# A change to a kernel

A Trainium2 kernel in raw Bass. Each change is traced through the code before it is run; then its result is given, and at the end why.

## The inputs

From the reference program:

~~~python
D_MODEL = 1024
BATCH = 1
SEQ = 256
DEPTH = 1
DEC_BATCH = 8
DEC_SEQ = 1
PAST_LEN = 1024
PAGE_SIZE = 128
R_HEADS = 4
R_DK = 128
R_DV = 256
R_CHUNK = 128
A_HEADS = 8
A_DH = 128
MOBA_BLOCK = 256
MOBA_TOPK = 3
Q_CHUNK = 64
ROPE_THETA = 10000.0
N_GROUPS = 4
EXPERTS_PER_GROUP = 8
N_EXPERTS = N_GROUPS * EXPERTS_PER_GROUP
D_EXPERT = 256
TOP_K_INNER = 2
EPS = 1e-6
R_QK_W = R_HEADS * R_DK
R_V_W = R_HEADS * R_DV
A_W = A_HEADS * A_DH
D_IN = 2 * R_QK_W + 2 * R_V_W + 3 * A_W + 2 * D_MODEL
kernel_name = 'retention_moba_hier_moe_step'
_drawn_inputs = setup_inputs
def setup_inputs(seed: int = 0) -> dict:
    key = jax.random.key(seed)
    ks = jax.random.split(key, 20)
    n_pages = PAST_LEN // PAGE_SIZE
    n_used = DEC_BATCH * n_pages
    n_pool = (n_used * 5 + 3) // 4
    perm = jax.random.permutation(ks[0], n_pool)
    page_table = perm[:n_used].reshape(DEC_BATCH, n_pages).astype(jnp.int32)
    f32 = jnp.float32
    nrm = lambda k, shape, s: jax.random.normal(k, shape, f32) * s
    return {
        'x_prompt': nrm(ks[1], (BATCH, SEQ, D_MODEL), 1.0),
        'x_sample': nrm(ks[2], (DEC_BATCH, DEC_SEQ, D_MODEL), 1.0),
        'cache_k': nrm(ks[3], (DEPTH, n_pool, PAGE_SIZE, A_HEADS, A_DH), 1.0),
        'cache_v': nrm(ks[4], (DEPTH, n_pool, PAGE_SIZE, A_HEADS, A_DH), 1.0),
        'state_ret': nrm(ks[5], (DEPTH, DEC_BATCH, R_HEADS, R_DK, R_DV), 0.1),
        'page_table': page_table,
        'norm_mix': 1.0 + nrm(ks[6], (DEPTH, D_MODEL), 0.02),
        'w_in': nrm(ks[7], (DEPTH, D_MODEL, D_IN), D_MODEL ** -0.5),
        'w_ret_o': nrm(ks[8], (DEPTH, R_V_W, D_MODEL), R_V_W ** -0.5),
        'w_att_o': nrm(ks[9], (DEPTH, A_W, D_MODEL), A_W ** -0.5),
        'w_o': nrm(ks[10], (DEPTH, D_MODEL, D_MODEL), D_MODEL ** -0.5),
        'norm_ffn': 1.0 + nrm(ks[11], (DEPTH, D_MODEL), 0.02),
        'w_router_group': nrm(ks[12], (DEPTH, D_MODEL, N_GROUPS), D_MODEL ** -0.5),
        'b_router_group': nrm(ks[13], (DEPTH, N_GROUPS), 0.01),
        'w_router_expert': nrm(ks[14], (DEPTH, D_MODEL, N_GROUPS, EXPERTS_PER_GROUP), D_MODEL ** -0.5),
        'b_router_expert': nrm(ks[15], (DEPTH, N_GROUPS, EXPERTS_PER_GROUP), 0.01),
        'w_gate': nrm(ks[16], (DEPTH, N_EXPERTS, D_MODEL, D_EXPERT), D_MODEL ** -0.5),
        'w_up': nrm(ks[17], (DEPTH, N_EXPERTS, D_MODEL, D_EXPERT), D_MODEL ** -0.5),
        'w_down': nrm(ks[18], (DEPTH, N_EXPERTS, D_EXPERT, D_MODEL), D_EXPERT ** -0.5),
        'norm_final': 1.0 + nrm(ks[19], (D_MODEL,), 0.02),
    }
def setup_inputs(seed=0):
    import zlib
    import numpy as np
    out = dict(_drawn_inputs(seed))
    spreads = {}
    factors = {'b_router_group': 8.0, 'b_router_expert': 5.99, 'norm_final': 2.826}
    for name, (base, spread) in spreads.items():
        noise = np.random.default_rng([zlib.crc32(name.encode()), seed]).standard_normal(out[name].shape)
        drawn = base * np.exp(spread * noise) if base else spread * noise
        out[name] = __import__('jax').numpy.asarray(drawn.astype(out[name].dtype))
    for name, factor in factors.items():
        out[name] = (out[name] * factor).astype(out[name].dtype)
    return out
~~~

## The kernel

This version passes the check below. Parts that the changes do not touch are left out, as marked.

~~~python
from contextlib import ExitStack
import numpy as np
import concourse.bass as bass
from concourse import mybir
from concourse.alu_op_type import AluOpType as ALU
ACT = mybir.ActivationFunctionType
AX = mybir.AxisListType
F32 = mybir.dt.float32
I32 = mybir.dt.int32
P = 128
DM = 1024
KT = DM // P
S = 256
NB = 8
T = S + NB
RH, RDV = 4, 256
AH, DH = 8, 128
PAST = 1024
NPG = PAST // P
NPOOL = 80
G, EPG = 4, 8
NE = G * EPG
DE = 256
# ... lines 24 to 44 stand in the diff
    _at += _w
CW = _at
def shape_constants():
    c = np.zeros((P, CW), np.float32)
    def put(name, value, rows=P):
        a, b = COL[name]
        c[:rows, a:b] = np.asarray(value, np.float32).reshape(-1, b - a)
# ... lines 52 to 60 left out
    put("rdec", np.tile(np.exp(ld[:, None] * (i + 1)).reshape(1, -1), (P, 1)))
    put("kdec", np.exp(ld[None, :] * (P - 1 - i)[:, None]))
    inv = (np.float32(10000.0) ** (-np.arange(64, dtype=np.float32) / np.float32(64))).astype(np.float32)
    pos = np.concatenate([np.arange(S), np.full(NB, PAST)]).astype(np.float32)
    ang = (pos[None, :] * np.concatenate([inv, inv])[:, None]).astype(np.float32)
    sign = np.where(i < 64, -1, 1)[:, None]
    put("rope", np.concatenate([np.cos(ang), sign * np.sin(ang)], 1))
# ... lines 68 to 74 stand in the diff
    n, m = np.meshgrid(np.arange(4), np.arange(4), indexing="ij")
    put("before", np.tile((m < n).reshape(1, -1), (P, 1)))
    put("after", np.tile((m > n).reshape(1, -1), (P, 1)))
    put("spread", np.repeat(np.eye(NB), AH, 1), NB)
    return c
LD = [float(np.log(1.0 - 2.0 ** (-5.0 - h))) for h in range(RH)]
RING = 6
UC = 256
N_IN = 8192 // UC
# ... lines 84 to 88 left out
def unit_order():
    order = [("in", n) for n in range(N_IN)]
# ... lines 91 to 93 left out
    order = [u for u in order if u != ("ret_o", 3)] + [("ret_o", 3)]
    order += [("att_o", j) for j in range(N_O)] + [("w_o", j) for j in range(N_O)]
    return order
UNITS = unit_order()
# ... lines 98 to 125 left out
def build(nc, x_prompt, x_sample, cache_k, cache_v, state_ret, page_table, norm_mix, w_in, w_ret_o, w_att_o,
# ... lines 127 to 129 left out
    with ctx:
        def sb(name, shape, dt=F32):
            return ctx.enter_context(nc.sbuf_tensor(name, shape, dt))
        def pb(name, shape):
            return ctx.enter_context(nc.psum_tensor(name, shape, F32))
        def sem(name):
# ... lines 136 to 142 stand in the diff
        kpage = [kall[:, DM * i:DM * (i + 1)] for i in range(KRING)]
        cst = sb("cst", [P, CW])
        gain = sb("gain", [P, DM])
        gT = sb("gT", [P, KT])
        fT = sb("fT", [P, KT])
        fcol = sb("fcol", [P, KT])
        rows_a, rows_b = sb("rows_a", [P, DM]), sb("rows_b", [P, DM])
        xs = sb("xs", [P, 3, DM])
# ... lines 151 to 172 left out
        st = sb("st", [P, 16])
# ... lines 174 to 200 left out
        dcol = zr[0:64, 1700:1764]
        sm64 = zr[0:64, 1800:1900]
# ... lines 203 to 209 stand in the diff
        gate_up_w += [headT[:, :, 0:2048], zflat[:, 0:4096].rearrange("p (a c) -> p a c", a=2)]
        down_w = [None, None, zflat[:, 4096:6144], hT[:, :, :].rearrange("p a b -> p (a b)")[:, 0:2048],
                  scr[:, 0:2048], qb_all[:, :, :].rearrange("p a b -> p (a b)"), cst[:, COL["causal"][0]:COL["causal"][0] + 2048]]
        for i in range(2):
# ... lines 214 to 220 stand in the diff
        pickT = zt
        h2n = (gain, rows_a, rows_b)
        fbuf = [ring[i][:, 0:DM] for i in range(4)]
# ... lines 224 to 231 stand in the diff
        def small(rows, *dims):
            w = int(np.prod(dims))
            ap = rt[0:rows, r_at[0]:r_at[0] + w]
            r_at[0] += w
            if len(dims) == 2:
                ap = ap.rearrange("p (a b) -> p a b", a=dims[0])
            if len(dims) == 3:
                ap = ap.rearrange("p (a b c) -> p a b c", a=dims[0], b=dims[1])
            return ap
        lg, tex1, wide, wide2 = small(P, 3, G + NE), small(P, 3, G + 1), small(P, 3, NE), small(P, 3, NE)
        gtmp, ghot = small(P, 3, G), small(P, 3, G)
        gmx, m1, m2, best, gsum, wsum = (small(P, 3) for _ in range(6))
# ... lines 244 to 253 stand in the diff
        zps = [pb(f"zps{i}", [P, 512]) for i in range(2)]
        nps = [pb(f"nps{i}", [P, 512]) for i in range(2)]
        bps = pb("bps", [P, 1024])
        mps = pb("mps", [P, 1024])
        accs = [bps, mps]
        def cc(name, rows=P):
            a, b = COL[name]
            return cst[0:rows, a:b]
        ident, ones, upper = cc("ident"), cc("ones"), cc("upper")
        (s_x, s_const, s_tab, s_router_in) = map(sem, ("x_in", "const_in", "page_table_in", "router_in"))
        s_ident, s_gT, s_wre, h_sq, h_rs, h_row = map(sem, ("ident_in", "gain_column_in", "router_expert_in", "h_square", "h_rsqrt", "h_root_row"))
# ... lines 265 to 271 left out
        rope_done, pchain = map(sem, ("rope_done", "pool_chain"))
        q_out, v_out = map(sem, ("q_rows_out", "v_rows_out"))
        qb_in = [sem(f"qb_in{i}") for i in range(2)]
        vb_in = [[sem(f"vb_in{i}{c}") for c in range(2)] for i in range(2)]
        out_done = sem("out_done")
        a_S, a_P, a_PT, a_PTc, a_O, a_Oc, a_mx, a_ex = map(sem, (
            "a_S", "a_P", "a_PT", "a_PTc", "a_O", "a_Oc", "a_mx", "a_ex"))
        r_B, r_Bc, r_Bs, r_qd, r_C, r_fin, r_N, r_X, r_Xc, r_silu, r_st = map(sem, (
            "r_B", "r_Bc", "r_Bs", "r_qd", "r_C", "r_fin", "r_N", "r_X", "r_Xc", "r_silu", "r_st"))
        r_root = sem("r_root")
        d_S, d_O, d_mul, d_N, d_X, d_Xc, d_qm = map(sem, (
            "d_S", "d_O", "d_mul", "d_N", "d_X", "d_Xc", "d_qm"))
        st_in = [sem(f"st_in{i}") for i in range(3)]
# ... lines 285 to 298 stand in the diff
        gu_in = [sem(f"gate_up_in{i}") for i in range(SETS)]
        d_in = [sem(f"down_in{i}") for i in range(SETS)]
        o_w, d_last, past_wait = map(sem, ("o_w", "down_last", "past_wait"))
        o_x = [sem(f"o_x{t}") for t in range(3)]
        f_sq, f_gained, f_root, e_selx = map(sem, ("final_square", "final_gained", "final_root", "e_selx"))
        fgain = sem("fgain")
        block = ctx.enter_context(nc.Block())
        @block.sync
        def _(sp):
# ... lines 308 to 311 left out
            def slot_free(n):
                if n < RING:
                    return
                kind, j = UNITS[n - RING]
# ... lines 316 to 396 left out
            sp.wait_ge(z_ready, 2 * (N_IN + 3 * N_O))
# ... lines 398 to 404 stand in the diff
                down_in(e % SETS, e)
            downs = SETS
            for e in range(SETS, NE):
                sp.wait_ge(e_GU, e + 1 - SETS)
# ... lines 409 to 439 left out
        def _(pool):
            link_n = [0]
            def link(ins):
                link_n[0] += 1
                ins.then_inc(pchain, 1)
                pool.wait_ge(pchain, link_n[0])
            def rotate(i):
                m = ROTATED[i]
                a, _ = COL["rope"]
                pool.wait_ge(zt_done, m + 1)
# ... lines 450 to 457 stand in the diff
                rotate(i)
# ... lines 459 to 497 left out
                    state_in(b + 1)
# ... lines 499 to 525 stand in the diff
            pool.tensor_tensor(fbuf[1][0:NB, :], xs[0:NB, 2, :], gain[0:NB, :], ALU.mult).then_inc(f_gained, 1)
            pool.wait_ge(out_done, 16 * 6)
            for i in range(3):
                pool.wait_ge(st_out[i], 16 * len(range(i, NB, 3)))
        @block.scalar
        def _(act):
            act.dma_start(gT[:, :], norm_mix.rearrange("o (p k) -> p (o k)", k=KT)).then_inc(s_gT, 16)
            act.dma_start(cst[:, 0:2 * P], consts[:, 0:2 * P]).then_inc(s_ident, 16)
            act.dma_start(cst[:, 2 * P:CW], consts[:, 2 * P:CW]).then_inc(s_const, 16)
            def load_x():
                for t in range(2):
                    act.dma_start(xs[:, t, :], x_prompt[0, P * t:P * (t + 1), :]).then_inc(s_x, 16)
                act.dma_start(xs[0:NB, 2, :], x_sample.rearrange("b s d -> (b s) d")).then_inc(s_x, 16)
            chain = [0]
            def link(ins):
                chain[0] += 1
                ins.then_inc(acts, 1)
                act.wait_ge(acts, chain[0])
            def copy(out, in_):
                return act.activation(out, in_, ACT.Copy)
# ... lines 546 to 628 left out
            for m in range(2 * N_IN):
# ... lines 630 to 648 left out
                if m + 1 in SAMPLE_AT:
                    b = SAMPLE_AT.index(m + 1)
                    act.wait_ge(st_in[b % 3], 16 * (b // 3 + 1))
                    for h in range(RH):
                        act.activation(stt[b % 3][:, h, :], stt[b % 3][:, h, :], ACT.Copy,
                                       scale=float(np.exp(LD[h]))).then_inc(d_mul, 1)
# ... lines 655 to 671 left out
            for k in range(8):
# ... lines 673 to 677 left out
                copy(zt[m % 2][:, :], zps[m % 2][:, 0:T]).then_inc(zt_done, 1)
                if k == 6:
                    act.wait_ge(n_done, 2 * (N_ROWS + 6))
                    for t in (0, 2):
                        act.activation(h2n[t][0:ROWS[t], 0:768], xs[0:ROWS[t], t, 0:768], ACT.Square,
# ... lines 683 to 692 stand in the diff
                act.wait_ge(e_GU, n)
                act.activation(hid[par], nps[par][:, 0:64], ACT.Silu).then_inc(e_sg, 1)
            def h_copy(par, q, i, n, used):
# ... lines 696 to 698 left out
                copy(acT[q % 2][:, 64 * i:64 * (i + 1)], nps[par][:, 256:256 + FB * CAP]).then_inc(e_Hc, 1)
            def y_copy(bank, rows, half, n):
                act.wait_ge(e_D, n)
                copy(ysb[rows, 512 * half:512 * (half + 1)], bank[rows, :]).then_inc(e_Dc, 1)
# ... lines 703 to 716 left out
            with act.If(extra > 0):
                with act.Fori(0, XT) as j:
# ... lines 719 to 724 left out
                    act.wait_ge(e_Sc, j * 2 + (2 * NQUAD + 2))
                    act.sem_inc(past_wait, 1)
            act.wait_ge(t_exp, 1)
            def square(t):
                act.wait_ge(e_C, t + 1)
                act.activation((fbuf[0], ring[5][:, 0:DM])[t], accs[t][:, :], ACT.Square,
                               accum_out=st[:, 12 + t:13 + t]).then_inc(f_sq, 1)
            square(0)
            act.wait_ge(e_Sc, 2 * NQUAD)
            act.activation(fsq, xs[0:NB, 2, :], ACT.Square, accum_out=st[0:NB, 14:15]).then_inc(f_sq, 1)
            square(1)
            act.wait_ge(f_root, 1)
            act.activation(fbuf[2], xs[:, 0, :], ACT.Copy, scale=st[:, 9:10]).then_inc(o_x[0], 1)
            act.wait_ge(f_gained, 1)
            act.activation(fsam, fbuf[1][0:NB, :], ACT.Copy, scale=st[0:NB, 11:12]).then_inc(o_x[2], 1)
            act.wait_ge(o_x[2], 1)
            act.dma_start(y_sample.rearrange("b s d -> (b s) d"), fsam).then_inc(o_w, 16)
            act.wait_ge(o_w, 48)
            act.wait_ge(r_st, 16 * RH)
        @block.tensor
        def _(pe):
# ... lines 746 to 985 left out
            pe.wait_ge(t_oh, 1)
# ... lines 987 to 1022 stand in the diff
                w = gate_up_w[b].rearrange("p a (k f) -> p a k f", k=KT)
                for k in range(KT):
# ... lines 1025 to 1031 stand in the diff
                pe.wait_ge(e_ac, n)
                pe.sem_inc(past_wait, 1)
                for h in range(2):
                    at = slice(64 * h, 64 * (h + 1))
                    mm = pe.matmul(nps[par][at, 256:256 + 64], hid[par][at, :], ident[at, at], start=True, stop=True,
                                   tile_position=(64 * h, 64 * h))
# ... lines 1038 to 1049 left out
            def pick_turn(q, rows, n, x_copied):
                pe.wait_ge(e_pick, n)
                pe.wait_ge(e_Tc, x_copied)
                pe.sem_inc(past_wait, 1)
                for t, r in enumerate(ROWS):
                    mm = tr(zps[0][0:rows, P * t:P * t + r], pick[q % 2][0:r, t, 0:rows], r)
                mm.then_inc(e_pickT, 1)
            def add_rows(t, q, half, rows):
                return pe.matmul(accs[t][:, 512 * half:512 * (half + 1)], pickT[q % 2][0:rows, P * t:P * (t + 1)],
                                 ysb[0:rows, 512 * half:512 * (half + 1)], start=False, stop=True, skip_group_check=True)
            def sample_rows(bank, q, half, rows):
                pe.matmul(bank[0:NB, :], pickT[q % 2][0:rows, S:T], ysb[0:rows, 512 * half:512 * (half + 1)],
                          start=True, stop=True).then_inc(e_S, 1)
            y_n, s_n = [0], [0]
            def quad_half(q, half):
                pe.wait_ge(e_pickTc, q + 1)
                pe.wait_ge(e_Dc, 2 * q + half + 1)
                for t in range(2):
                    add_rows(t, q, half, P)
                pe.wait_ge(e_Dc, y_n[0])
                if s_n[0]:
                    pe.wait_ge(e_Sc, s_n[0])
# ... lines 1072 to 1086 stand in the diff
                    pe.wait_ge(d_last, 64)
                if y_n[0] and not last:
                    pe.wait_ge(e_Dc, y_n[0])
                if s_n[0]:
                    pe.wait_ge(e_Sc, s_n[0])
# ... lines 1092 to 1115 stand in the diff
            quad_down(q, 0)
            quad_down(q, 1)
            pe.wait_ge(e_pickTc, NQUAD)
            pe.wait_ge(e_Dc, 2 * NQUAD - 1)
            sample_rows(zps[1], q, 0, P)
            add_rows(0, q, 0, P)
            pe.wait_ge(e_Dc, 2 * NQUAD)
# ... lines 1123 to 1126 left out
            pe.wait_ge(t_exp, 1)
            extra = pe.value_load(texp_i[0:1, XT:XT + 1], min_val=0, max_val=XT)
# ... lines 1129 to 1138 stand in the diff
                                pe.wait_ge(e_Dc, j * 4 + (2 * a + 2 * NQUAD + 1))
                            down(zps[1], 0, [(a, j * 16 + 16 * (-(-NE // SETS) + 1))], half, j * 2 + (a + NE + 1))
                        pe.wait_ge(e_pickTc, j * 2 + (a + NQUAD + 1))
                        pe.wait_ge(e_Dc, j * 4 + (2 * a + 2 * NQUAD + 2))
                        pe.sem_inc(past_wait, 1)
# ... lines 1144 to 1150 left out
        def _(v):
            chain = [0]
            def link(ins):
                chain[0] += 1
                ins.then_inc(dve, 1)
                v.wait_ge(dve, chain[0])
# ... lines 1157 to 1184 left out
            def page(p):
# ... lines 1186 to 1189 left out
                for h in range(AH):
                    kh = kpage[p % KRING][:, P * h:P * (h + 1)]
                    ins = v.tensor_tensor_reduce(kh, kh, qb[b % 2][:, P * h:P * (h + 1)], 1.0, 0.0, ALU.mult, ALU.add,
# ... lines 1193 to 1316 left out
            v.tensor_tensor(w1, w1, cc("before", 64), ALU.mult)
            link(v.tensor_tensor(w2, w2, cc("after", 64), ALU.mult))
# ... lines 1319 to 1337 left out
            link(v.tensor_scalar(dcol, cc("ident", 64)[:, 0:64], sm64[:, 7:8], None, ALU.mult))
# ... lines 1339 to 1379 left out
            for t, r in enumerate(ROWS):
                ins = v.tensor_tensor_reduce(junkx[0:r, 256 * t:256 * (t + 1)], xs[0:r, t, 768:1024], xs[0:r, t, 768:1024],
# ... lines 1382 to 1390 left out
            for t, r in enumerate(ROWS):
                ins = v.scalar_tensor_tensor(out=lg[0:r, t, :], in0=bps[0:r, 512 + 64 * t:512 + 64 * t + G + NE],
                                             scalar=st[0:r, 9 + t:10 + t], in1=brt[0:r, :], op0=ALU.mult, op1=ALU.add)
            link(ins)
            def first_max(vals, w, mx, diff, tmp, hot):
                shape = [P, 3, w]
                order = cc("order")[:, 0:w].unsqueeze(1).to_broadcast(shape)
# ... lines 1398 to 1409 left out
            first_max(el, NE, m2, wide, wide2, oh2)
            link(v.tensor_tensor(oh, oh1, oh2, ALU.add))
# ... lines 1412 to 1440 stand in the diff
                link(v.reciprocal(gsum, gsum))
                link(v.tensor_scalar(wsum, tex1[:, :, G], 1.0, None, ALU.add))
                link(v.reciprocal(wsum, wsum))
                link(v.tensor_tensor(wk[:, 0, :], wsum, gsum, ALU.mult))
                link(v.tensor_tensor(wk[:, 1, :], wk[:, 0, :], tex1[:, :, G], ALU.mult))
                shape = [P, 3, NE]
                v.tensor_copy(posE, mps[:, 0:3 * NE].rearrange("p (t e) -> p t e", t=3))
                v.tensor_tensor(wide, oh1, wk[:, 0, :].unsqueeze(2).to_broadcast(shape), ALU.mult)
                link(v.tensor_tensor(wide2, oh2, wk[:, 1, :].unsqueeze(2).to_broadcast(shape), ALU.mult))
                link(v.tensor_tensor(wE, wide, wide2, ALU.add))
            def tile_counts():
                v.wait_ge(t_pos, 2)
# ... lines 1453 to 1457 left out
                v.sem_inc(t_lhs, 1)
            def tile_tables():
# ... lines 1460 to 1465 stand in the diff
                                     cc("edge").unsqueeze(1).to_broadcast([P, 6, EDGES]), ALU.is_gt))
                link(v.tensor_reduce(full6, edge6, AX.X, ALU.add))
# ... lines 1468 to 1471 left out
                link(v.tensor_tensor(xB, cc("tile").unsqueeze(1).to_broadcast([P, 6, XT]),
                                     tile6.unsqueeze(2).to_broadcast([P, 6, XT]), ALU.is_equal))
# ... lines 1474 to 1484 stand in the diff
                    link(v.tensor_scalar(xt2[:, 0:NE - 1], xbase[0:1, 1:NE], j + 0.5, None, ALU.is_lt))
# ... lines 1486 to 1525 stand in the diff
                    tile_counts()
                for (q, half), at in ADD_AT.items():
                    if at == e:
# ... lines 1529 to 1536 stand in the diff
            sample_add(nps[1], 1, 2 * NQUAD)
# ... lines 1538 to 1550 stand in the diff
                        sample_add((zps, nps)[half][1], half, j * 2 + (2 * NQUAD + half + 1))
                    v.wait_ge(e_C, j + 3)
                    v.wait_ge(e_Sc, j * 2 + (2 * NQUAD + 2))
                    v.sem_inc(past_wait, 1)
            v.wait_ge(e_Sc, 2 * NQUAD)
            v.wait_ge(fgain, 16)
            v.wait_ge(f_sq, 1)
            link(v.tensor_tensor(xs[:, 0, :], accs[0][:, :], gain[:, :], ALU.mult))
            v.wait_ge(f_sq, 3)
# ... lines 1560 to 1581 left out
    for i, shape in enumerate(_OUT):
# ... lines 1583 to 1586 left out
~~~

## The check

Each version is built for the chip and then run in the instruction-level simulator with its race detector on. The run must end, and the outputs must be finite and agree with the reference within bounds. A version can fail by a data race, a semaphore race, a deadlock, NaN or inf, wrong values, a read of memory that it has not written, or a refusal by the build. The simulator fills memory that was never written with NaN and refuses most reads of bytes that still belong to an earlier tile.

## Change 1, to the kernel above

~~~diff
--- before.py
+++ after.py
@@ -24,21 +24,19 @@
 FB = DE // P
 CAP = 32
 TILES = P // CAP
-NPAIR = NE // 2
+HK = KT // 2
 NQUAD = NE // 4
 ADD_AT = {(q, half): 4 * q + 6 + half + 2 * (q == 0) for q in range(NQUAD - 1) for half in range(2)}
 EDGES = (T - 1) // CAP
 XT = (2 * T) // (CAP + 1)
-NT = NE + XT
 BIG = 1.0e30
-NOWHERE = 4096
 SETS = 7
 EPS = 1e-6
 TOPK = 3
 ROWS = (P, P, NB)
 _WIDTHS = [("ident", P), ("ones", P), ("upper", P), ("causal", 3 * P), ("rmask", RH * P), ("rdec", RH * P),
            ("kdec", RH), ("rope", 2 * T), ("diag", NB * NB), ("own", AH), ("spread", NB * AH), ("edge", EDGES), ("slot", CAP),
-           ("order", NE), ("val", 6), ("tile", XT), ("before", 16), ("after", 16)]
+           ("order", NE), ("tile", XT), ("before", 16), ("after", 16)]
 COL, _at = {}, 0
 for _n, _w in _WIDTHS:
     COL[_n] = (_at, _at + _w)
@@ -68,7 +66,6 @@
     put("edge", np.tile(CAP * np.arange(1, EDGES + 1) - 0.5, (P, 1)))
     put("slot", np.tile(np.arange(CAP), (P, 1)))
     put("order", np.tile(64 - np.arange(NE), (P, 1)))
-    put("val", i[:, None] + np.array([[T * k + P * t - NOWHERE for k in range(2) for t in range(3)]]))
     put("tile", np.tile(np.arange(XT), (P, 1)))
     put("diag", np.tile(np.eye(NB).reshape(1, -1), (P, 1)))
     put("own", np.tile(np.eye(AH), (NB, 1)), NB * AH)
@@ -136,7 +133,6 @@
             return ctx.enter_context(nc.semaphore(name))
         q_rows = nc.dram_tensor("q_rows", [NB, DM], F32, kind="Internal").ap()
         v_rows = nc.dram_tensor("v_rows", [NB, DM], F32, kind="Internal").ap()
-        h2_rows = nc.dram_tensor("h2_rows", [T, DM], F32, kind="Internal").ap()
         ring_all = sb("ring_all", [P, RING, 2048])
         ring = [ring_all[:, i, :] for i in range(RING)]
         kall = sb("kall", [P, KRING * DM])
@@ -203,7 +199,6 @@
         mtmp = [qb[0][:, T * i:T * (i + 1)] for i in range(2)]
         rt = zr[:, 4096:6144]
         v_soon = [kall[:, 0:2048], kall[:, 2048:4096], zdec_all[:, 0:2048], zdec_all[:, 2048:4096]]
-        xg = [rows_b[2 * CAP * i:2 * CAP * (i + 1), :] for i in range(2)]
         ysb = rows_a
         scores_f = scores[:, :, :].rearrange("p a b -> p (a b)")
         gate_up_w = [None, None] + [w.rearrange("p (a c) -> p a c", a=2) for w in (kall[:, 0:4096], zdec_all[:, :], zr[:, 0:4096])]
@@ -214,7 +209,8 @@
             g = (U_MOE + 3 * i) % RING
             gate_up_w[i] = ring_all[:, g:g + 2, :]
             down_w[i] = ring[(g + 2) % RING]
-        xgT = [gain[:, 512 * i:512 * (i + 1)] for i in range(2)]
+        xgT = [buf[:, :].rearrange("p (k s) -> p k s", k=KT) for buf in (gain, rows_b)]
+        chosen = sb("chosen", [P, 3, P])
         acT = [scores_f[:, 256 * i:256 * (i + 1)] for i in range(2)]
         hid = [qdT[:, 64 * i:64 * (i + 1)] for i in range(2)]
         pick = [t[:, :].rearrange("p (t c) -> p t c", t=3) for t in (sm, pT)]
@@ -224,8 +220,6 @@
         fsam, fsq = ring[4][0:NB, 0:DM], ring[4][0:NB, DM:2 * DM]
         qrow, krow = zdec[:, 0:DM], zdec[:, DM:2 * DM]
         gst = sb("gst", [P, 2, 24])
-        tidx_i = sb("tidx_i", [P, NT], I32)
-        tcol = sb("tcol", [P, 2], I32)
         texp_i = sb("texp_i", [1, XT + 1], I32)
         wk = sb("wk", [P, 2, 3])
         r_at = [0]
@@ -244,10 +238,9 @@
         oh12, oh, prod = small(P, 6, NE), small(P, 3, NE), small(P, 6, NE)
         oh1, oh2 = oh12[:, 0:3, :], oh12[:, 3:6, :]
         pos6, base6, tile6, full6, slot6, edge6 = small(P, 6), small(P, 6), small(P, 6), small(P, 6), small(P, 6), small(P, 6, EDGES)
-        onA, onB, xB = small(P, 6, CAP), small(P, 6, NE), small(P, 6, XT)
-        xA = onA
-        posE, wE, xBw, selx = small(P, 3, NE), small(P, 3, NE), small(P, 6, XT), prod
-        dest, wrap, xbase = small(P, NT), small(P, NT), small(P, NE)
+        xA, xB, xBw, xBr = small(P, 6, CAP), small(P, 6, XT), small(P, 6, XT), small(P, 6, XT)
+        posE, wE, rE, selx = small(P, 3, NE), small(P, 3, NE), small(P, 3, NE), prod
+        xbase = small(P, NE)
         xcnt, xtmp, xcnt_b = small(NE, 1), small(NE, 1), small(NE, P)
         xcum, xt2, xexp = small(1, NE), small(1, NE), small(1, XT + 1)
         assert r_at[0] <= 2048
@@ -285,14 +278,12 @@
         st_out = [sem(f"st_out{i}") for i in range(3)]
         f_S, f_mx, f_ex, f_P, f_PT, f_PTc, f_att, f_new, f_nT = map(sem, (
             "f_S", "f_mx", "f_ex", "f_P", "f_PT", "f_PTc", "f_att", "f_new", "f_nT"))
-        m_done, h2_out, pw_zero, f_vo, f_own = map(sem, ("m_done", "h2_out", "pw_zero", "f_vo", "f_own"))
+        m_done, pw_zero, f_vo, f_own = map(sem, ("m_done", "pw_zero", "f_vo", "f_own"))
         x_T, x_Tc, y_T, wr_done, l_T, l_Tc, t_log, h2_root = map(sem, (
             "x_T", "x_T_copied", "y_T", "router_scaled", "logits_T", "logits_T_copied", "t_log", "h2_root"))
-        y_sq, t_oh, t_pos, t_lhs, t_idx, t_e2 = map(sem, (
-            "y_square", "t_oh", "t_pos", "t_lhs", "t_idx", "t_e2"))
-        t_exp, t_tabs = map(sem, (
-            "t_exp", "t_tabs"))
-        x_in2 = [sem(f"xg_in{i}") for i in range(2)]
+        y_sq, t_oh, t_pos, t_lhs, t_read, t_e2, t_exp = map(sem, (
+            "y_square", "t_oh", "t_pos", "t_lhs", "t_read", "t_e2", "t_exp"))
+        e_chosen = sem("e_chosen")
         e_T, e_Tc, e_GU, e_sg, e_ac, e_H, e_Hc, e_D, e_Dc = map(sem, (
             "e_T", "e_Tc", "e_GU", "e_sg", "e_ac", "e_H", "e_Hc", "e_D", "e_Dc"))
         e_pick, e_pickT, e_pickTc, e_S, e_Sc, e_C = map(sem, ("e_pick", "e_pickT", "e_pickTc", "e_S", "e_Sc", "e_C"))
@@ -398,7 +389,7 @@
             down_in(3, 3)
             sp.wait_ge(l_T, 1)
             down_in(4, 4)
-            sp.wait_ge(h2_out, 48)
+            sp.wait_ge(h2_root, 1)
             down_in(5, 5)
             def next_down(e):
                 sp.wait_ge(e_D, 2 * ((e - SETS) // 4 + 1))
@@ -450,8 +441,6 @@
                 pool.tensor_tensor(zt[m % 2][:, :], zt[m % 2][:, :], cst[:, a:a + T], ALU.mult)
                 link(pool.tensor_tensor(zs[m % 2], zs[m % 2], cst[:, a + T:a + 2 * T], ALU.mult))
                 pool.tensor_tensor(turned[i], zt[m % 2][:, :], zs[m % 2], ALU.add).then_inc(rope_done, 1)
-            for lo, hi in ((0, 584), (648, DM)):
-                link(pool.memset(rows_b[:, lo:hi], 0.0))
             pool.dma_start(wr[:, :, G:G + NE], w_re[0].rearrange("(k p) g e -> p k (g e)", p=P)).then_inc(s_wre, 16)
             pool.wait_ge(s_const, 16)
             for i in range(18):
@@ -499,27 +488,9 @@
             state_out(NB - 1)
             pool.wait_ge(r_X, RH)
             pool.memset(pw, 0.0).then_inc(pw_zero, 1)
-            pool.wait_ge(h2_out, 48)
-            pool.wait_ge(t_idx, 1)
-            def gather(par, rows, col):
-                pool.indirect_dma_start(out=rows, out_offset=None, in_=h2_rows,
-                                        in_offset=bass.IndirectOffsetOnAxis(ap=col, axis=0),
-                                        bounds_check=T - 1, oob_is_err=False).then_inc(x_in2[par], 16)
-            for p in range(NPAIR):
-                if p >= 2:
-                    pool.wait_ge(e_T, p - 1)
-                gather(p % 2, xg[p % 2], tidx_i[0:2 * CAP, p:p + 1])
-            base = link_n[0]
             pool.wait_ge(t_exp, 1)
             extra = pool.value_load(texp_i[0:1, XT:XT + 1], min_val=0, max_val=XT)
-            pool.wait_ge(t_idx, 2)
             with pool.If(extra > 0):
-                with pool.Fori(0, XT) as j:
-                    pool.wait_ge(e_T, j + NPAIR)
-                    pool.tensor_copy(tcol[:, 0:1], tidx_i[:, bass.ds(j + NE, 1)]).then_inc(pchain, 1)
-                    pool.wait_ge(pchain, j + (base + 1))
-                    pool.sem_inc(past_wait, 1)
-                    gather(0, xg[0][0:CAP, :], tcol[0:CAP, 0:1])
                 pool.wait_ge(e_Sc, 2 * NQUAD + 2 * XT)
             pool.wait_ge(e_Sc, 2 * NQUAD)
             pool.wait_ge(fgain, 16)
@@ -683,10 +654,6 @@
                                        accum_out=st[0:ROWS[t], 6 + t:7 + t]).then_inc(y_sq, 1)
             act.wait_ge(l_T, 1)
             copy(lgs[:, :], bps[0:G + NE, 0:T]).then_inc(l_Tc, 1)
-            act.wait_ge(h2_root, 1)
-            for t, r in enumerate(ROWS):
-                link(act.activation(h2n[t][0:r, :], xs[0:r, t, :], ACT.Copy, scale=st[0:r, 9 + t:10 + t]))
-                act.dma_start(h2_rows[P * t:P * t + r, :], h2n[t][0:r, :]).then_inc(h2_out, 16)
             act.wait_ge(t_lhs, 1)
             act.activation(tex1, tex1, ACT.Exp).then_inc(t_e2, 1)
             def silu(par, n):
@@ -987,36 +954,24 @@
             pe.matmul(mps[:, 0:3 * NE], upper, oh, start=True, stop=False, skip_group_check=True)
             pe.matmul(mps[:, NE:3 * NE], ones, oh[:, 0:1, :].to_broadcast([P, 2, NE]), start=False, stop=False, skip_group_check=True)
             pe.matmul(mps[:, 2 * NE:3 * NE], ones, oh[:, 1, :], start=False, stop=True, skip_group_check=True).then_inc(t_pos, 1)
-            def row_table(out, a, b):
-                for q in range(6):
-                    r = ROWS[q % 3]
-                    for c in range(TILES):
-                        mm = pe.matmul(out[CAP * c:CAP * (c + 1), :], a[0:r, q, :], b[0:r, q, :], start=(q == 0), stop=(q == 5),
-                                       tile_position=(0, CAP * c), skip_group_check=True)
-                mm.then_inc(t_tabs, 1)
-            pe.wait_ge(t_lhs, 2)
-            row_table(bps[:, 768:768 + NE], onA, onB)
+            def chosen_rows(out, k, slots):
+                for t, r in enumerate(ROWS):
+                    mm = pe.matmul(out, xs[0:r, t, k:DM:KT], chosen[0:r, t, 0:slots], start=(t == 0), stop=(t == 2))
+                return mm
+            def quad_x(bank, q, half):
+                pe.wait_ge(e_chosen, q + 1)
+                for k in range(HK):
+                    mm = chosen_rows(bank[:, P * k:P * (k + 1)], HK * half + k, P)
+                mm.then_inc(e_T, 1)
+            for half in range(2):
+                quad_x(zps[half], 0, half)
             for t, r in enumerate(ROWS):
                 mm = pe.matmul(mps[0:NE, 512:513], oh[0:r, t, :], ones[0:r, 0:1], start=(t == 0), stop=(t == 2))
             mm.then_inc(t_pos, 1)
             def tile_base():
-                pe.wait_ge(t_lhs, 3)
+                pe.wait_ge(t_lhs, 2)
                 pe.matmul(mps[:, 640:640 + NE], xcnt_b, upper[0:NE, 0:NE], start=True, stop=True)
                 pe.matmul(mps[:, 704:705], xcnt_b, ones[0:NE, 0:1], start=True, stop=True).then_inc(t_pos, 1)
-            def tile_rows():
-                pe.wait_ge(t_lhs, 4)
-                row_table(bps[:, 768:768 + XT], xA, xB)
-            def x_tr(par, x_value, copied, picked, rows):
-                if copied is not None:
-                    pe.wait_ge(e_Tc, copied)
-                if picked is not None:
-                    pe.wait_ge(e_pickTc, picked)
-                pe.wait_ge(x_in2[par], x_value)
-                pe.sem_inc(past_wait, 1)
-                for k in range(KT):
-                    at = slice(2 * CAP * par, 2 * CAP * par + rows)
-                    mm = pe.transpose(zps[0][:, 2 * CAP * k:2 * CAP * k + rows], xg[par][0:rows, k:DM:KT], ident[at, at])
-                mm.then_inc(e_T, 1)
             def gate_up(par, x, b, x_copied, landed):
                 pe.wait_ge(e_Tc, x_copied)
                 pe.wait_ge(gu_in[b], landed)
@@ -1025,7 +980,7 @@
                     for q in range(TILES):
                         f = P * (q % 2) + 64 * (q // 2)
                         mm = pe.matmul(nps[par][CAP * q:CAP * (q + 1), 0:P].rearrange("p (a f) -> p a f", a=2),
-                                       x[:, 2 * CAP * k:2 * CAP * k + CAP], w[:, :, k, f:f + 64], start=(k == 0), stop=(k == KT - 1),
+                                       x[:, k, :], w[:, :, k, f:f + 64], start=(k == 0), stop=(k == KT - 1),
                                        tile_position=(0, CAP * q), skip_group_check=True)
                 mm.then_inc(e_GU, 1)
             def h_tr(par, n):
@@ -1072,15 +1027,18 @@
                 sample_rows(zps[1], q, half, P)
                 s_n[0] += 1
             def residual_in():
-                pe.wait_ge(t_idx, 2)
+                pe.wait_ge(t_read, 1)
                 for t in range(2):
                     for half in range(2):
                         pe.matmul(accs[t][:, 512 * half:512 * (half + 1)], ident, xs[:, t, 512 * half:512 * (half + 1)],
                                   start=True, stop=True, skip_group_check=True)
-            def pair_x(p):
-                x_tr(p % 2, 16 * (p // 2 + 1), p if p >= 1 else None, (p - 1) // 2 if p >= 3 else None, 2 * CAP)
+            def next_quad_x(q, half):
+                pe.wait_ge(e_Tc, 2 * q + half)
+                if q >= 2 or half == 1:
+                    pe.wait_ge(e_pickTc, q - 1 + half)
+                quad_x(zps[0], q, half)
             def expert_gate_up(e):
-                gate_up(e % 2, xgT[e // 2 % 2][:, CAP * (e % 2):], e % SETS, e // 2 + 1, 32 * (e // SETS + 1))
+                gate_up(e % 2, xgT[e // 4 % 2][:, :, CAP * (e % 4):CAP * (e % 4 + 1)], e % SETS, 2 * (e // 4 + 1), 32 * (e // SETS + 1))
             def quad_down(q, half):
                 last = q == NQUAD - 1 and half == 1
                 if last:
@@ -1092,24 +1050,20 @@
                 down(nps[0] if last else zps[1], q, [(e % SETS, 16 * (e // SETS + 1)) for e in range(4 * q, 4 * q + 4)],
                      half, 4 * q + 4)
                 y_n[0] += 1
-            pe.wait_ge(t_idx, 1)
-            pair_x(0)
             for e in range(NE):
                 expert_gate_up(e)
-                if e % 2 == 0 and e // 2 + 1 < NPAIR:
-                    pair_x(e // 2 + 1)
+                if e % 2 == 1 and e // 4 + 1 < NQUAD:
+                    next_quad_x(e // 4 + 1, e % 4 // 2)
                 if e >= 5 and e % 4 in (1, 2):
                     quad_down(e // 4 - 1, e % 4 - 1)
                 h_tr(e % 2, e + 1)
                 if e % 4 == 2:
-                    pick_turn(e // 4, P, e // 4 + 1, min(e // 2 + 2, NPAIR))
+                    pick_turn(e // 4, P, e // 4 + 1, min(2 * (e // 4) + 3, 2 * NQUAD))
                 for (q, half), at in ADD_AT.items():
                     if at == e:
                         quad_half(q, half)
                 if e == 2:
                     tile_base()
-                if e == 4:
-                    tile_rows()
                 if e == 7:
                     residual_in()
             q = NQUAD - 1
@@ -1129,10 +1083,16 @@
             with pe.If(extra > 0):
                 with pe.Fori(0, XT // 2) as j:
                     for a in range(2):
-                        x_tr(0, j * 32 + 16 * (a + NPAIR // 2 + 1), j * 2 + (a + NPAIR), j * 2 + (a + NQUAD), CAP)
-                        gate_up(0, xgT[0], a, j * 2 + (a + NPAIR + 1), j * 32 + 32 * (-(-NE // SETS) + 1))
+                        pe.wait_ge(e_Tc, j * 2 + (a + 2 * NQUAD))
+                        pe.wait_ge(e_pickTc, j * 2 + (a + NQUAD))
+                        pe.wait_ge(e_chosen, j * 2 + (a + NQUAD + 1))
+                        pe.sem_inc(past_wait, 1)
+                        for k in range(KT):
+                            mm = chosen_rows(zps[0][:, CAP * k:CAP * (k + 1)], k, CAP)
+                        mm.then_inc(e_T, 1)
+                        gate_up(0, xgT[0][:, :, 0:CAP], a, j * 2 + (a + 2 * NQUAD + 1), j * 32 + 32 * (-(-NE // SETS) + 1))
                         h_tr(0, j * 2 + (a + NE + 1))
-                        pick_turn(0, CAP, j * 2 + (a + NQUAD + 1), j * 2 + (a + NPAIR + 1))
+                        pick_turn(0, CAP, j * 2 + (a + NQUAD + 1), j * 2 + (a + 2 * NQUAD + 1))
                         pe.wait_ge(e_Sc, j * 4 + (2 * a + 2 * NQUAD))
                         for half in range(2):
                             if half:
@@ -1412,29 +1372,20 @@
             v.sem_inc(t_oh, 1)
             link(v.tensor_tensor(tex1[:, :, G], m2, m1, ALU.subtract))
             v.sem_inc(t_lhs, 1)
-            link(v.tensor_tensor(onB, oh12, cc("val").unsqueeze(2).to_broadcast([P, 6, NE]), ALU.mult))
+            link(v.tensor_tensor(rE, oh, st[:, 9:12].unsqueeze(2).to_broadcast([P, 3, NE]), ALU.mult))
+            def at_slots(out, q, pos):
+                shape = [P, 3, 4, CAP]
+                return v.tensor_tensor(out, cc("slot").unsqueeze(1).unsqueeze(1).to_broadcast(shape),
+                                       pos[:, :, 4 * q:4 * (q + 1)].unsqueeze(3).to_broadcast(shape), ALU.is_equal)
+            def choose(q, pos):
+                if q >= 1:
+                    v.wait_ge(e_T, 2 * q)
+                out = chosen[:, :, :].rearrange("p t (e c) -> p t e c", e=4)
+                link(at_slots(out, q, pos))
+                v.tensor_tensor(out, out, rE[:, :, 4 * q:4 * (q + 1)].unsqueeze(3).to_broadcast([P, 3, 4, CAP]),
+                                ALU.mult).then_inc(e_chosen, 1)
             v.wait_ge(t_pos, 1)
-            pos = mps[:, 0:3 * NE].rearrange("p (t e) -> p t e", t=3)
-            for k in range(2):
-                ins = v.tensor_tensor(prod[:, 3 * k:3 * k + 3, :], oh12[:, 3 * k:3 * k + 3, :], pos, ALU.mult)
-            link(ins)
-            link(v.tensor_reduce(pos6, prod, AX.X, ALU.add))
-            link(v.tensor_tensor(onA, cc("slot").unsqueeze(1).to_broadcast([P, 6, CAP]),
-                                 pos6.unsqueeze(2).to_broadcast([P, 6, CAP]), ALU.is_equal))
-            v.sem_inc(t_lhs, 1)
-            def rows_from(table, rows, lo, hi):
-                d, w = dest[rows, lo:hi], wrap[rows, lo:hi]
-                link(v.tensor_scalar(d, table, float(NOWHERE), None, ALU.add))
-                return d, w
-            v.wait_ge(t_tabs, 1)
-            d, w = rows_from(bps[0:2 * CAP, 768:768 + NE], slice(0, 2 * CAP), 0, NE)
-            link(v.tensor_scalar(w, d, T - 0.5, -float(T), ALU.is_gt, ALU.mult))
-            for i in range(2):
-                at = slice(CAP * i, CAP * (i + 1))
-                ins = v.tensor_tensor(tidx_i[at, 0:NPAIR], w[at, i:NE:2], d[at, i:NE:2], ALU.add)
-            link(ins)
-            v.sem_inc(t_idx, 1)
-            d, w = rows_from(bps[:, 768:768 + NE], slice(0, P), 0, NE)
+            choose(0, mps[:, 0:3 * NE].rearrange("p (t e) -> p t e", t=3))
             def token_weights():
                 v.wait_ge(t_e2, 1)
                 link(v.tensor_reduce(gsum, tex1[:, :, 0:G], AX.X, ALU.add))
@@ -1460,6 +1411,11 @@
                 v.wait_ge(t_pos, 3)
                 link(v.tensor_copy(xbase, mps[:, 640:640 + NE]))
                 link(v.tensor_copy(xexp[:, XT:XT + 1], mps[0:1, 704:705]))
+                v.sem_inc(t_read, 1)
+                for k in range(2):
+                    ins = v.tensor_tensor(prod[:, 3 * k:3 * k + 3, :], oh12[:, 3 * k:3 * k + 3, :], posE, ALU.mult)
+                link(ins)
+                link(v.tensor_reduce(pos6, prod, AX.X, ALU.add))
                 link(v.tensor_tensor(prod, oh12, xbase.unsqueeze(1).to_broadcast([P, 6, NE]), ALU.mult))
                 link(v.tensor_reduce(base6, prod, AX.X, ALU.add))
                 link(v.tensor_tensor(edge6, pos6.unsqueeze(2).to_broadcast([P, 6, EDGES]),
@@ -1474,11 +1430,11 @@
                 for k in range(2):
                     ins = v.tensor_tensor(xBw[:, 3 * k:3 * k + 3, :], xB[:, 3 * k:3 * k + 3, :],
                                           wk[:, k, :].unsqueeze(2).to_broadcast([P, 3, XT]), ALU.mult)
+                    ins = v.tensor_tensor(xBr[:, 3 * k:3 * k + 3, :], xB[:, 3 * k:3 * k + 3, :],
+                                          st[:, 9:12].unsqueeze(2).to_broadcast([P, 3, XT]), ALU.mult)
                 link(ins)
-                link(v.tensor_tensor(xB, xB, cc("val").unsqueeze(2).to_broadcast([P, 6, XT]), ALU.mult))
                 link(v.tensor_tensor(xA, cc("slot").unsqueeze(1).to_broadcast([P, 6, CAP]),
                                      slot6.unsqueeze(2).to_broadcast([P, 6, CAP]), ALU.is_equal))
-                v.sem_inc(t_lhs, 1)
             def tile_experts():
                 link(v.memset(st[:, 14:15], 1.0))
                 for j in range(XT):
@@ -1486,40 +1442,37 @@
                     link(v.tensor_reduce(xexp[:, j:j + 1], xt2[:, 0:NE - 1], AX.X, ALU.add))
                 link(v.tensor_copy(texp_i[:, :], xexp))
                 v.sem_inc(t_exp, 1)
-            def tile_rows():
-                v.wait_ge(t_tabs, 2)
-                d, w = rows_from(bps[:, 768:768 + XT], slice(0, P), NE, NT)
-                link(v.tensor_scalar(w, d, T - 0.5, -float(T), ALU.is_gt, ALU.mult))
-                link(v.tensor_tensor(tidx_i[:, NE:NT], w, d, ALU.add))
-                v.sem_inc(t_idx, 1)
-            def x_copy(par, n, rows):
+            def x_copy(out, bank, ks, n):
                 v.wait_ge(e_T, n)
-                v.tensor_tensor(xgT[par].rearrange("p (k s) -> p k s", k=KT)[:, :, 0:rows],
-                                zps[0][:, :].rearrange("p (k s) -> p k s", k=KT)[:, :, 0:rows],
-                                fT[:, :].unsqueeze(2).to_broadcast([P, KT, rows]), ALU.mult).then_inc(e_Tc, 1)
+                shape = [P, ks.stop - ks.start, out.shape[-1]]
+                v.tensor_tensor(out[:, ks, :], bank.rearrange("p (k s) -> p k s", k=shape[1]),
+                                fT[:, ks].unsqueeze(2).to_broadcast(shape), ALU.mult).then_inc(e_Tc, 1)
+            def quad_x_copy(bank, q, half):
+                x_copy(xgT[q % 2], bank[:, :], slice(HK * half, HK * (half + 1)), 2 * q + half + 1)
             def hidden(par, n):
                 v.wait_ge(e_sg, n)
                 v.tensor_tensor(hid[par], hid[par], nps[par][:, 64:128], ALU.mult).then_inc(e_ac, 1)
             def pick_rows(q):
                 if q >= 2:
                     v.wait_ge(e_pickT, q - 1)
-                shape = [P, 3, 4, CAP]
                 out = pick[q % 2].rearrange("p t (e c) -> p t e c", e=4)
-                slots = cc("slot").unsqueeze(1).unsqueeze(1).to_broadcast(shape)
-                of = slice(4 * q, 4 * (q + 1))
-                link(v.tensor_tensor(out, slots, posE[:, :, of].unsqueeze(3).to_broadcast(shape), ALU.is_equal))
-                v.tensor_tensor(out, out, wE[:, :, of].unsqueeze(3).to_broadcast(shape), ALU.mult).then_inc(e_pick, 1)
+                link(at_slots(out, q, posE))
+                v.tensor_tensor(out, out, wE[:, :, 4 * q:4 * (q + 1)].unsqueeze(3).to_broadcast([P, 3, 4, CAP]),
+                                ALU.mult).then_inc(e_pick, 1)
             def sample_add(bank, half, n):
                 v.wait_ge(e_S, n)
                 at = xs[0:NB, 2, 512 * half:512 * (half + 1)]
                 v.tensor_tensor(at, at, bank[0:NB, :], ALU.add).then_inc(e_Sc, 1)
-            x_copy(0, 1, 2 * CAP)
+            for half in range(2):
+                quad_x_copy(zps[half], 0, half)
+            token_weights()
             for e in range(NE):
                 hidden(e % 2, e + 1)
-                if e % 2 == 0 and e // 2 + 1 < NPAIR:
-                    x_copy((e // 2 + 1) % 2, e // 2 + 2, 2 * CAP)
-                if e == 0:
-                    token_weights()
+                if e // 4 + 1 < NQUAD:
+                    if e % 4 == 0:
+                        choose(e // 4 + 1, posE)
+                    if e % 2 == 1:
+                        quad_x_copy(zps[0], e // 4 + 1, e % 4 // 2)
                 if e % 4 == 1:
                     pick_rows(e // 4)
                 if e == 1:
@@ -1529,8 +1482,6 @@
                         sample_add(zps[1], half, 2 * q + half + 1)
                 if e == 3:
                     tile_tables()
-                if e == 5:
-                    tile_rows()
                 if e == 9:
                     tile_experts()
             sample_add(zps[1], 0, 2 * NQUAD - 1)
@@ -1538,13 +1489,19 @@
             extra = v.value_load(texp_i[0:1, XT:XT + 1], min_val=0, max_val=XT)
             with v.If(extra > 0):
                 with v.Fori(0, XT) as j:
-                    x_copy(0, j + (NPAIR + 1), CAP)
+                    shape = [P, 6, CAP]
+                    v.wait_ge(e_T, j + 2 * NQUAD)
+                    v.sem_inc(past_wait, 1)
+                    v.tensor_tensor(selx, xA, xBr[:, :, bass.ds(j, 1)].to_broadcast(shape), ALU.mult).then_inc(e_selx, 1)
+                    v.wait_ge(e_selx, j * 2 + 1)
+                    v.sem_inc(past_wait, 1)
+                    v.tensor_tensor(chosen[:, :, 0:CAP], selx[:, 0:3, :], selx[:, 3:6, :], ALU.add).then_inc(e_chosen, 1)
+                    x_copy(xgT[0][:, :, 0:CAP], zps[0][:, 0:KT * CAP], slice(0, KT), j + (2 * NQUAD + 1))
                     hidden(0, j + (NE + 1))
                     v.wait_ge(e_pickT, j + NQUAD)
                     v.sem_inc(past_wait, 1)
-                    shape = [P, 6, CAP]
                     v.tensor_tensor(selx, xA, xBw[:, :, bass.ds(j, 1)].to_broadcast(shape), ALU.mult).then_inc(e_selx, 1)
-                    v.wait_ge(e_selx, j + 1)
+                    v.wait_ge(e_selx, j * 2 + 2)
                     v.sem_inc(past_wait, 1)
                     v.tensor_tensor(pick[0][:, :, 0:CAP], selx[:, 0:3, :], selx[:, 3:6, :], ALU.add).then_inc(e_pick, 1)
                     for half in range(2):
~~~

### Trace

Step 1. Hunks in the diff's order.
- Constants: `HK` = 4 in, `NPAIR`, `NT`, `NOWHERE` out; `val` leaves the table.
- DRAM `h2_rows` removed.
- `xg` removed. `xgT` becomes two full buffers, `gain` and `rows_b`, viewed [P, 8, 128]. New `chosen` [P, 3, 128].
- `tidx_i`, `tcol` removed. Small tables: `xA`, `xB`, `xBw`, `xBr`, `rE`.
- Semaphores: `h2_out`, `t_idx`, `t_tabs`, `x_in2` out; `t_read`, `e_chosen` in.
- sync: `down_in(5, 5)` waits on `h2_root`.
- gpsimd: memset of `rows_b` and both gathers removed.
- scalar: the scaled copy of `xs` and its store to `h2_rows` removed.
- tensor: `chosen_rows`, `quad_x`, `next_quad_x` read `xs` and write zps; `row_table`, `x_tr`, `tile_rows` removed.
- vector: `choose`, `at_slots`, `quad_x_copy`, `rE`, `xBr`; the extra loop is rewritten.

Step 2. Space. The `small` sum: 315 (`lg`, `tex1`, `wide`, `wide2`) + 24 + 18 = 357; + 480 (`oh12`, `oh`, `prod`) = 837; + 30 + 48 = 915; + 192 + 3·96 = 1395; + 288 = 1683; + 32 = 1715; + 130 = 1845; + 32 + 32 + 17 = 1926. `assert r_at[0] <= 2048` holds. `chosen` adds 1536 bytes per partition against about 224 removed. The SBUF total cannot be formed, and the growth is small.

Step 3. Layout of the product. `xs[0:r, t, k:DM:KT]` as stationary is [r, 128], and `chosen[0:r, t, 0:128]` moves 128 columns. Output partition i is feature 8i+k, column s is a slot, as `fT[:, ks]` expects. Four k of 128 columns fill 512 fp32, one bank. Each k opens and closes its group (t=0 start, t=2 stop) before the next start. The Trainium skill's PSUM page says a start clears bits and not data, so the finished groups keep their values. The scale comes from `rE` = `oh` · `st[:, 9:12]`, and equality with the slot picks the row. The arithmetic matches the former scaled row, provided `xs` still holds what it held.

Step 4. Is `st[8:128, 11]` written before `rE` reads it? The root's lines are left out, as is whatever fills `lg` there. The matmul reads only `chosen[0:r, ...]`, so such rows cannot reach the product. Whether the read itself is of written bytes stays unseen.

Step 5. Quad 0. DVE runs `choose(0, mps...)` after `t_pos` 1, giving `e_chosen` 1. PE fills zps[0] and zps[1], giving `e_T` 1 and 2. DVE copies both, giving `e_Tc` 2. `gate_up` of e=0..3 waits `e_Tc` 2. `token_weights` waits `t_e2`, which ACT gives after `t_lhs` 1, already incremented. No cycle.

Step 6. Quad 1. DVE at e=0: `choose(1)` waits `e_T` 2, so the overwrite of `chosen` follows quad 0's reads; `e_chosen` 2. PE at e=1: `next_quad_x(1, 0)` waits `e_Tc` 2 and `e_chosen` 2, giving `e_T` 3. DVE at e=1 copies, `e_Tc` 3. PE at e=2: `pick_turn` waits `e_Tc` min(3, 16) = 3. PE at e=3: half 1 waits `e_Tc` 3 and `e_pickTc` 1. DVE copies at e=3, `e_Tc` 4, which e=4 waits for. Last quad: q=7 is filled at e=25 and 27, `e_T` 16, and e=28 waits `e_Tc` 16. The counts agree.

Step 7. `xgT[q % 2]` reuse. Quad 2's copy at DVE e=5 waits `e_T` 5, given by PE after gate_up of e=5, so the quad 0 reads of `gain` are over. That closes this buffer.

Step 8. `t_lhs`: 1 after `tex1`, 2 in `tile_counts`, and `tile_base` waits 2. `t_read` is incremented after `xbase` and `xexp` leave mps, and `residual_in` at e=7 waits for it; `posE` was copied from mps earlier in DVE order. Residual writes over bps and mps are covered.

Step 9. Who else writes `xs` now that it is read through all 32 experts? Formerly the rows went to `h2_rows` once, before any expert. `sample_add` does `v.tensor_tensor(at, at, bank[0:NB, :], ALU.add)` with `at = xs[0:NB, 2, 512 * half:...]`. By `ADD_AT`, (0, 0) is at e = 0+6+0+2 = 8, (0, 1) at 9, (1, 0) at 10. PE reads `xs[0:8, 2, k:DM:KT]`, which spans both halves, for quad 3 at e=9 and 11, up to quad 7 at e=25 and 27. The bytes overlap.

Step 10. Is anything ordering the first such pair? DVE at e=8: `hidden`, `choose(3, posE)` giving `e_chosen` 4, then `sample_add(zps[1], 0, 1)`, which waits `e_S` 1, writes `xs` and gives `e_Sc` 1. PE at e=8: `quad_half(0, 0)` ends in `sample_rows`, whose increment is `e_S` 1; `s_n[0]` is 0, so it takes no `e_Sc` wait. PE at e=9: `expert_gate_up(9)` waits `e_Tc` 2·3 = 6 (DVE e=7) and `gu_in[2]` 64. Then `next_quad_x(3, 0)` waits `e_Tc` 6, `e_pickTc` 2 and `e_chosen` 4. All of these come before the DVE's `xs` write. The first `e_Sc` wait is in `quad_down(1, 0)`, called after `next_quad_x` at e=9. So the DVE write of `xs[0:8, 2, 0:512]` and the PE reads of those elements are both released by e=8 events and nothing orders them.

Step 11. Could an unseen load line order them through `gu_in[2]`? Expert 9 reuses the set that expert 2 freed, and its load would have to wait on `e_Sc`; no printed line suggests that. Even with an order, at e=11, and in all later quads, sample rows routed to the first quads hold x plus those quads' expert outputs.

Step 12. The extra loop. `e_selx` runs 2j+1, 2j+2. `e_chosen` j+9 matches PE's `j * 2 + (a + NQUAD + 1)`. `e_T` waits are j+16 then j+17, and `e_Tc` agrees. It reads `xs` after the sample adds too, so there a sample row can hold x plus its own expert outputs, scaled by the root of the old x.

Step 13. Weighing. The counters, slots and banks hold. The lost snapshot `h2_rows` leaves PE reading `xs` sample rows while DVE accumulates into them, first at e=8/9 with no ordering wait. The race exists on every schedule and should be reported before any comparison of values; wrong values rank second, an unwritten `st` row third. Forecast: a data race on `xs[0:8, 2, :]`.

Verdict before the run: it fails with a data race (chance of passing: 4 in 100).

### Result

The version failed with a data race.

~~~text
RaceCondition: Single-core race (core 0)
READ(xs) without proper synchronization with prior op WRITE(xs) which is DVE instruction #1443, but this READ is only synchronized with DVE instructions through #1442.
Prior Instruction I-8402 : DVE TensorTensor wait:S[e_S]>=1 out=[dt.float32@xs_set+2048:[[3072, 8], [1, 512]]] in=[dt.float32@xs_set+2048:[[3072, 8], [1, 512]], dt.float32@zps1_set:[[512, 8], [1, 512]]] op=AluOpType.add  update:S[e_Sc]++1
Current Instruction I-5389 :  PE Matmult out=[dt.float32@zps0_set:[[512, 128], [1, 128]]] in=[dt.float32@chosen_set+256:[[384, 8], [1, 128]], dt.float32@xs_set+2048:[[3072, 8], [8, 128]]] start_tensor_calc=False stop_tensor_calc=True tile_size=(32, 128) tile_position=(0, 0) 
~~~

## Trying a fix

Steps 9 and 10 found this fault. DVE instruction #1443 (I-8402) is the first `sample_add`, released by `e_S`, writing `xs` columns 0:512 of sample tile 2. The PE Matmult I-5389 is the `t` = 2 term of `chosen_rows` reading those 8 rows into zps[0]. PE is synchronized only through #1442.

~~~diff
--- before.py
+++ after.py
@@ -956,6 +956,7 @@
             pe.matmul(mps[:, 2 * NE:3 * NE], ones, oh[:, 1, :], start=False, stop=True, skip_group_check=True).then_inc(t_pos, 1)
             def chosen_rows(out, k, slots):
-                for t, r in enumerate(ROWS):
-                    mm = pe.matmul(out, xs[0:r, t, k:DM:KT], chosen[0:r, t, 0:slots], start=(t == 0), stop=(t == 2))
+                for t, at in enumerate((slice(0, P), slice(0, P), slice(32, 32 + NB))):
+                    mm = pe.matmul(out, xs[at, t, k:DM:KT], chosen[at, t, 0:slots], start=(t == 0), stop=(t == 2),
+                                   tile_position=(at.start, 0))
                 return mm
             def quad_x(bank, q, half):
@@ -1374,4 +1375,6 @@
             v.sem_inc(t_lhs, 1)
             link(v.tensor_tensor(rE, oh, st[:, 9:12].unsqueeze(2).to_broadcast([P, 3, NE]), ALU.mult))
+            link(v.tensor_copy(xs[32:32 + NB, 2, :], xs[0:NB, 2, :]))
+            link(v.tensor_copy(rE[32:32 + NB, 2, :], rE[0:NB, 2, :]))
             def at_slots(out, q, pos):
                 shape = [P, 3, 4, CAP]
@@ -1386,5 +1389,7 @@
                                 ALU.mult).then_inc(e_chosen, 1)
             v.wait_ge(t_pos, 1)
-            choose(0, mps[:, 0:3 * NE].rearrange("p (t e) -> p t e", t=3))
+            link(v.tensor_copy(posE, mps[:, 0:3 * NE].rearrange("p (t e) -> p t e", t=3)))
+            link(v.tensor_copy(posE[32:32 + NB, 2, :], posE[0:NB, 2, :]))
+            choose(0, posE)
             def token_weights():
                 v.wait_ge(t_e2, 1)
@@ -1396,5 +1401,4 @@
                 link(v.tensor_tensor(wk[:, 1, :], wk[:, 0, :], tex1[:, :, G], ALU.mult))
                 shape = [P, 3, NE]
-                v.tensor_copy(posE, mps[:, 0:3 * NE].rearrange("p (t e) -> p t e", t=3))
                 v.tensor_tensor(wide, oh1, wk[:, 0, :].unsqueeze(2).to_broadcast(shape), ALU.mult)
                 link(v.tensor_tensor(wide2, oh2, wk[:, 1, :].unsqueeze(2).to_broadcast(shape), ALU.mult))
@@ -1436,4 +1440,7 @@
                 link(v.tensor_tensor(xA, cc("slot").unsqueeze(1).to_broadcast([P, 6, CAP]),
                                      slot6.unsqueeze(2).to_broadcast([P, 6, CAP]), ALU.is_equal))
+                for q in (2, 5):
+                    link(v.tensor_copy(xA[32:32 + NB, q, :], xA[0:NB, q, :]))
+                    link(v.tensor_copy(xBr[32:32 + NB, q, :], xBr[0:NB, q, :]))
             def tile_experts():
                 link(v.memset(st[:, 14:15], 1.0))
~~~

PE reads a copy in `xs[32:40, 2, :]` that `sample_add` never writes, so the race goes, and so does the stale scaling in the extra loop. `rE`, `posE`, `xA` and `xBr` are copied to the same partitions, so `chosen` lines up. No space or semaphore count changes. The risks are a left-out use of those idle `xs` rows, refusal of row tile (32, 0) or of a copy across start partitions, and a second fault in the change hidden behind this race. Chance of passing: 76 in 100.

The patched version passed the check.

The run confirms that the race is gone and the outputs agree; it was not run on a chip. The patch cures the fault, since `chosen_rows` reads rows that `sample_add` leaves alone. It keeps the change and gives up idle rows 32:40 of `xs`, with more DVE work before `choose(0, posE)`. No run tested the `xA` and `xBr` copies alone. The forecast's "No space or semaphore count changes" is false: eight added `link` calls each do `ins.then_inc(dve, 1)`. That those rows are idle was a guess at left-out lines.

## Why change 1 failed

Before the change, each row was scaled once into `h2_rows`, and the gathers waited for `h2_out` 48, so no expert read touched the accumulator.

The deciding rule is in the Trainium skill, on its page "Trainium Architecture — The Big Picture": the engines run in parallel and synchronize only through semaphores.

The trace in hindsight. Steps 9 and 10 decided it, and they hold. The numbers recounted (1926 for `small`, 224 bytes removed, `gu_in[2]` 64, `e_Tc` 6, `e_chosen` 4) stand.

Step 4 rested on left-out lines. The patched version still makes that whole-tile read for `rE` and passes, so for the simulator its doubt closes. Step 11 turned to unseen load waits, and the message shows that none orders the pair. The second fault, partial sums reaching the extra loop, as named in step 12, was not run by itself. The patched version does not have it, because its snapshot is taken before the first `sample_add`.

To carry over. When a change drops a snapshot and reads the source buffer directly, list every write to that buffer and check both its ordering against the new reads and whether the value read is still the original.
